# Transformer stack forward pass with banded attention, gated mixing and compressed attention

A Trainium2 kernel in raw Bass, and a series of changes to it. Each change is traced through the code, then its result is given.

SP streams weight pairs into `raw`, and GpSimd splits each unit into a high part `wh` and a low part `wl`, with `raw_in`, `split_done` and `unit_used` guarding the two slots. TensorE multiplies the units with split activations into eight PSUM banks, first through `DEPTH` layers of feed-forward, `mixer1` and feed-forward. A second block follows, with 18 projection units that rotate through `B[4]` to `B[7]`, a loop over `NKV` head groups and a last feed-forward. ScalarE applies activation functions and copies high parts, while VectorE evacuates banks, normalises, computes low parts and updates `x`. Every order between engines comes from counted semaphores.

## The inputs

The reference program's inputs, by name, type and shape:

~~~text
x: float32 [1, 512, 1024]
positions: int32 [1, 512]
ffn1_norm: float32 [2, 1024]
ffn1_w_gate: float32 [2, 1024, 2816]
ffn1_w_up: float32 [2, 1024, 2816]
ffn1_w_down: float32 [2, 2816, 1024]
mix_norm: float32 [2, 1024]
w_in: float32 [2, 1024, 2560]
pool_w: float32 [2, 4, 64, 64]
pool_scale: float32 [2, 256]
w_out: float32 [2, 1024, 1024]
ffn2_norm: float32 [2, 1024]
ffn2_w_gate: float32 [2, 1024, 2816]
ffn2_w_up: float32 [2, 1024, 2816]
ffn2_w_down: float32 [2, 2816, 1024]
final_norm: float32 [1024]
norm_mix_w_2: float32 [1, 1024]
w_in_2: float32 [1, 1024, 2328]
gmlp_norm_w_2: float32 [1, 512]
gmlp_ws_2: float32 [1, 8, 128, 128]
gmlp_bs_2: float32 [1, 8, 128]
cmp_pos_k_2: float32 [1, 32, 64]
cmp_pos_v_2: float32 [1, 32, 64]
cmp_k_w1_2: float32 [1, 2048, 256]
cmp_k_w2_2: float32 [1, 256, 64]
cmp_v_w1_2: float32 [1, 2048, 256]
cmp_v_w2_2: float32 [1, 256, 64]
gate_b_2: float32 [1, 24]
out_norm_a_w_2: float32 [1, 512]
out_norm_b_w_2: float32 [1, 512]
w_o_2: float32 [1, 1024, 1024]
norm_ffn_w_2: float32 [1, 1024]
w_gate_2: float32 [1, 1024, 2816]
w_up_2: float32 [1, 1024, 2816]
w_down_2: float32 [1, 2816, 1024]
final_norm_w_2: float32 [1024]
~~~

## The kernel

This version passes the check below. Parts that the changes do not touch are left out, as marked.

~~~python
from contextlib import ExitStack
import numpy as np
import concourse.bass as bass
from concourse import mybir
F32 = mybir.dt.float32
F32R = mybir.dt.float32r
I32 = mybir.dt.int32
ALU = mybir.AluOpType
ACT = mybir.ActivationFunctionType
P = 128
T = 512
D = 1024
KT = D // P
DEPTH = 2
DFF = 2816
FT = DFF // P
NQ = T // P
HD = 64
EPS = 1e-6
SCALE = HD ** -0.5
NEG = -1e30
POOL_W = 256
PAIRS = 6
WINDOWS = (2, 4, 8, 16)
PAD = 8
POOL_OPS = 4 + 10
NKV = 2
NCMP = (T - 32) // 16 + 1
CH = 256
NGATE = 24
SLABS = 16
U_FFN = 3 * FT
U_PROJ = 2 + 3 * PAIRS
U_OUT = KT
U_LAYER = 2 * U_FFN + U_PROJ + U_OUT
U_PROJ2 = 18
U_BLOCK2 = DEPTH * U_LAYER
U_ALL = U_BLOCK2 + U_PROJ2 + U_OUT + U_FFN
ORDER2 = [12, 13, 4, 5, 6, 7, 0, 1, 2, 3, 14, 16, 15, 17, 8, 9, 10, 11]
HEAD_ORDER = np.r_[0:8, 16:40, 8:16, 40:64]
ROPE_READS = 5
LAG2 = 3
TILES2 = (3, 0, 2, 1)
def shape_constants():
    p = np.arange(P)[:, None]
    c = np.arange(T + 384)[None, :]
    d = c - 384 - p
    count = (np.abs(d) <= 64) * 1 + ((d % 4 == 0) & (np.abs(d) <= 256)) + (d % 16 == 0)
    band = np.where(count > 0, np.log(np.maximum(count, 1)) / SCALE, NEG)
    tri = np.where(c[:, :T] - 384 <= p, 0.0, NEG)
    tq = (np.arange(NQ)[None, :, None] * P + np.arange(P)[:, None, None])
    seen = (16 * np.arange(NCMP)[None, None, :] + 31) <= tq
    pos = np.arange(T)
    inv = np.zeros((P, 2, T))
    for g, w in enumerate(WINDOWS):
        lo = np.maximum(pos - w // 2, 0)
        hi = np.minimum(pos + w - 1 - w // 2, T - 1)
        inv[64 * (g % 2):64 * (g % 2) + 64, g // 2, :] = 1.0 / (hi - lo + 1)
    dim = np.tile(HEAD_ORDER, 2)
    freq = np.where(dim < 16, np.float32(500000.0) ** (-(2 * (dim % 8)).astype(np.float32) / np.float32(16)), 0.0)
    cols = np.stack([freq, dim < 16, dim >= 16, (dim < 8) * 1.0 - ((dim >= 8) & (dim < 16))], 1)
    out = {
        "c_band": band, "c_tri": tri, "c_cmpbias": np.where(seen, 0.0, NEG), "c_cmpseen": seen,
        "c_ident": np.eye(P), "c_ones": np.ones((P, P)), "c_invcount": inv,
        "c_causal": p <= np.arange(P)[None, :], "c_rope": cols,
    }
    return {k: np.ascontiguousarray(v.astype(np.float32)) for k, v in out.items()}
def build(nc, d):
    ctx = ExitStack()
    with ctx:
        def sem(name):
            return ctx.enter_context(nc.semaphore(name))
        def sb(name, shape, dt=F32, at=ctx):
            return at.enter_context(nc.sbuf_tensor(name, shape, dt))
# ... lines 75 to 162 left out
        def svt(t):
            return shifted[:, t % 2, :].rearrange("p (c n) -> p c n", c=NQ)
# ... lines 165 to 185 left out
        srec2 = sb("srec2", [P, 2, 2], at=attn2)
        coef2 = sb("coef2", [P, 2, 2], at=attn2)
        cmax = sb("cmax", [P, NQ], at=attn2)
        cden = sb("cden", [P, NQ], at=attn2)
        attn2.close()
        mix2.close()
        B = [ctx.enter_context(nc.psum_tensor(f"bank{i}", [P, T], F32)) for i in range(8)]
        raw_in = [sem("raw_in0"), sem("raw_in1")]
        x_in = [sem("x_in0"), sem("x_in1")]
        gains_in = sem("gains_in")
        const_in = sem("const_in")
        const2_in = sem("const2_in")
        pos_in = sem("pos_in")
        w1k_in = sem("w1k_in")
        w1v_in = sem("w1v_in")
        out_done = sem("out_done")
        split_begun = sem("split_begun")
        hi_split = sem("hi_split")
        split_done = sem("split_done")
        unit_used = sem("unit_used")
        x_done = sem("x_done")
        sq_done = sem("sq_done")
        sq_used = sem("sq_used")
        ss_done = sem("ss_done")
        xh_done = sem("xh_done")
        xl_done = sem("xl_done")
        mean_done = sem("mean_done")
        root_done = sem("root_done")
        rstd_done = sem("rstd_done")
        layer_set = sem("layer_set")
        gu_evac = sem("gu_evac")
# ... lines 217 to 310 left out
        N_CONST = 5
        N_CONST2 = 14
        STAGED = 4
        LOW_PARTS = 7
        LAYER_COPIES = 3
        block = ctx.enter_context(nc.Block())
        @block.sync
        def _(sp):
            sp.dma_start(posi[:, :], d["positions"].to_broadcast([P, T])).then_inc(pos_in, 16)
            sp.dma_start(ropecol[:, :], d["c_rope"]).then_inc(pos_in, 16)
            sp.dma_start(x[:, 0:4, :], d["x"][:, 0:4, :]).then_inc(x_in[0], 16)
            def load_pair(pair, e, first):
                if not first:
                    sp.wait_ge(split_done, pair * 2 - 2)
                sp.dma_start(raw[:, e, :, :], d["stream"][pair]).then_inc(raw_in[e], 16)
            load_pair(0, 0, True)
            sp.dma_start(x[:, 4:8, :], d["x"][:, 4:8, :]).then_inc(x_in[1], 16)
            load_pair(1, 1, True)
            with sp.Fori(1, U_BLOCK2 // 4 + 1) as i:
                for e in range(2):
                    load_pair(i * 2 + e, e, False)
            sp.wait_ge(x_done, 8 * 8)
            for dst, name in ((wst, "ws_2"), (causal, "c_causal"), (tri, "c_tri"), (cmpbias, "c_cmpbias"),
                              (cmpseen, "c_cmpseen"), (wg, "wg_2"), (gateb, "gate_b_2"), (vec2, "vec_2"),
                              (poscol, "pos_2"), (w2v, "w2v_2")):
                sp.dma_start(dst[tuple([slice(None)] * len(dst.shape))], d[name]).then_inc(const2_in, 16)
            for half in range(2):
                sp.dma_start(w2k[:, :, HD * half:HD * half + HD], d["w2k_2"]).then_inc(const2_in, 16)
                sp.dma_start(bsb[HD * half:HD * half + HD, :, :],
                             d["bs_2"][half:half + 1].to_broadcast([HD, 4, P])).then_inc(const2_in, 16)
            sp.dma_start(w1[:, :, :], d["w1k_2"]).then_inc(w1k_in, 16)
            for e in range(2):
                load_pair((U_BLOCK2 // 4 + 1) * 2 + e, e, False)
            sp.wait_ge(hid_mm, 1)
            sp.dma_start(w1[:, :, :], d["w1v_2"]).then_inc(w1v_in, 16)
            with sp.Fori(U_BLOCK2 // 4 + 2, U_ALL // 4) as i:
                for e in range(2):
                    load_pair(i * 2 + e, e, False)
            sp.wait_ge(fin_done, KT)
            sp.dma_start(d["out"], x[:, :, :]).then_inc(out_done, 16)
            sp.wait_ge(out_done, 16)
        @block.gpsimd
        def _(pool):
            with pool.Fori(0, U_ALL // 4) as i:
                for e in range(2):
                    for h in range(2):
                        u = i * 4 + (2 * e + h)
                        if h == 0:
                            pool.wait_ge(raw_in[e], i * 16 + 16)
                        pool.wait_ge(unit_used, u + 1)
                        nc.gpsimd.nop().then_inc(split_begun, 1)
                        src = raw[:, e, h, :].rearrange("p (k n) -> p k n", k=8)
                        nc.gpsimd.tensor_scalar(wh[:, h, :, :], src, 1.0, 1.0, ALU.mult, ALU.mult)\
                            .then_inc(hi_split, 1)
                        pool.wait_ge(hi_split, u + 1)
                        nc.gpsimd.tensor_tensor(wl[:, h, :, :], src, wh[:, h, :, :].bitcast(F32),
                                                ALU.subtract).then_inc(split_done, 1)
        @block.tensor
        def _(pe):
# ... lines 370 to 375 left out
            def split_product(bank, slot, k, rh, rl, start, stop):
                mm = nc.tensor.matmul(bank, wh[:, slot, k, :], rh, start=start, stop=False)
                mm = nc.tensor.matmul(bank, wh[:, slot, k, :], rl, start=False, stop=False)
                return nc.tensor.matmul(bank, wl[:, slot, k, :], rh, start=False, stop=stop)
            def square_sum(prep, m, bank):
                pe.wait_ge(sq_done, prep * 8 + (m + 1))
                nc.tensor.matmul(bank[:, :], ones[:, :], sq[:, m % 4, :], start=(m == 0), stop=(m == KT - 1))\
                    .then_inc(sq_used, 1)
            def sum_of_sums(prep, bank):
                pe.wait_ge(const_in, 16 * N_CONST)
                pe.wait_ge(sq_used, prep * 8 + 12)
                nc.tensor.matmul(bank[:, :], ones[:, :], rstd[:, :], start=True, stop=True).then_inc(ss_done, 1)
            def first_unit(ready, u, bank):
                pe.wait_ge(split_done, u + 1)
                for k in range(KT):
                    pe.wait_ge(xl_done, ready * 8 + (k + 1))
                    mm = split_product(bank[:, :], 0, k, xh[:, k, :], xl[:, k, :], k == 0, k == KT - 1)
                mm.then_inc(unit_used, 1)
            def unit_blocks(u, slot, bank, ks, hi=xh, lo=xl):
                for k in ks:
                    if k == 0:
                        pe.wait_ge(split_done, u + 1)
                    mm = split_product(bank[:, :], slot, k, hi[:, k, :], lo[:, k, :], k == 0, k == KT - 1)
                if ks[-1] == KT - 1:
                    mm.then_inc(unit_used, 1)
            def feed_forward(n, prep, ready, u0):
                first_unit(ready, u0, B[0])
                for j in range(1, 4):
# ... lines 404 to 406 left out
                with pe.Fori(1, FT // 2) as i:
                    for j in range(4):
                        pe.wait_ge(gu_evac, i * 4 + (n * 2 * FT + (j - 3)))
                        unit_blocks(i * 4 + (u0 + j), j % 2, B[j], range(KT))
                def down(f, f0, at, first, last):
                    h, lo = acth[:, at, :], actl[:, at, :]
                    if not isinstance(at, int):
# ... lines 414 to 430 left out
            def mixer1(l):
# ... lines 432 to 437 left out
                def turn_back(pair):
                    pe.wait_ge(otok_done, pair + 2)
                    for i in range(NQ):
                        tr = nc.tensor.transpose(B[6][:, i * P:(i + 1) * P],
                                                 otok[:, 2 * i:2 * i + 2, :].rearrange("p h d -> p (h d)"), ident[:, :])
                    tr.then_inc(ot_done, 1)
                def pair_steps(j, e, more):
# ... lines 445 to 449 left out
                    def fill(count):
                        for n, k in [work.pop(0) for _ in range(count if more else 0)]:
                            if k == 0:
                                pe.wait_ge(proj_read, l * U_PROJ + j * 3 + (4 + n))
                            unit_blocks(u + n, (slot + n) % 2, B[(slot + n) % 2], [k])
                    def scores(s):
# ... lines 456 to 462 left out
                        nc.tensor.matmul(B[(5, 2)[s % 2]][:, :], qs[h:h + HD, e, a, i:i + P], kl[h:h + HD, e, :],
                                         start=False, stop=True).then_inc(s_done, 1)
                    def turn(s):
                        pe.wait_ge(exp_done, step0 + (s + 1))
# ... lines 467 to 512 left out
                    fill(1)
                    values(7)
                    fill(2)
                    if more:
                        turn_back(pair)
                with pe.Fori(0, 2) as it:
                    for e in range(2):
                        pair_steps(it * 2 + e, e, True)
                pair_steps(4, 0, True)
                pair_steps(5, 1, False)
                def out_blocks(m, ks_):
                    unit_blocks(u0 + (U_PROJ + m), m % 2, B[m], ks_, mh1, ml1)
                pe.wait_ge(ml_done, l * 8 + 8)
                out_blocks(0, range(KT - 1))
                turn_back(l * PAIRS + 5)
                out_blocks(1, range(KT - 1))
                pe.wait_ge(ml_done, l * 8 + 9)
                out_blocks(0, [KT - 1])
                out_blocks(1, [KT - 1])
                for m in range(2, KT):
                    out_blocks(m, range(KT))
            with pe.Fori(0, DEPTH) as l:
                feed_forward(l * 2, l * 3, l * 3, l * U_LAYER)
                mixer1(l)
                feed_forward(l * 2 + 1, l * 3 + 2, l * 3 + 2, l * U_LAYER + (U_FFN + U_PROJ + U_OUT))
            for m in range(KT):
                square_sum(6, m, B[0])
            u0 = U_BLOCK2
            first_unit(6, u0, B[4])
            unit_blocks(u0 + 1, 1, B[5], range(KT))
            sum_of_sums(7, B[0])
            def gate_products():
                pe.wait_ge(wg_done, 1)
                for k in range(KT):
# ... lines 547 to 551 left out
            def gate_turn():
                pe.wait_ge(gate_b, 1)
                pe.wait_ge(cmp_done, 3)
                for i in range(NQ):
                    tr = nc.tensor.transpose(B[0][:, NGATE * i:NGATE * (i + 1)], qall[0:NGATE, 0, i * P:(i + 1) * P],
                                             ident[0:NGATE, 0:NGATE])
                tr.then_inc(gate_tr, 1)
            def sum_squares2(n, src, bank):
                for t in range(4):
                    pe.wait_ge(sq2_done, 4 * n + t + 1)
                    mm = nc.tensor.matmul(bank[:, :], ones[:, :], src[:, t, :], start=(t == 0), stop=(t == 3))
                mm.then_inc(ss2_done, 1)
            def hidden(which, bank):
                pe.wait_ge(blk_done, 4 * which + 4)
                pe.wait_ge((w1k_in, w1v_in)[which], 16)
                for s in range(SLABS):
                    mm = nc.tensor.matmul(bank[0:NKV * NCMP, 0:CH], blk[:, which, s, :], w1[:, s, :],
                                          start=(s == 0), stop=(s == SLABS - 1))
                mm.then_inc(hid_mm, 1)
            def hidden_turn(which, bank):
                pe.wait_ge(hid_gelu, which + 1)
                for m in range(2):
                    tr = nc.tensor.transpose(bank[:, CH + HD * m:CH + HD * m + NKV * NCMP],
                                             hidt[0:NKV * NCMP, which, P * m:P * (m + 1)],
                                             ident[0:NKV * NCMP, 0:NKV * NCMP])
                tr.then_inc(hid_tr, 1)
            def compressed_keys():
                pe.wait_ge(hid_done, 1)
                for m in range(2):
                    mm = nc.tensor.matmul(B[2][:, 0:NKV * NCMP], w2k[:, m, :], hid[:, 0, m, :],
                                          start=(m == 0), stop=(m == 1))
                mm.then_inc(cmp_mm, 1)
# ... lines 584 to 613 left out
            def token_values(n):
                pe.wait_ge(evac2, 13 + n)
                pe.wait_ge(gt_done, 3 + n)
                for kt in range(NQ):
                    tr = nc.tensor.transpose(B[1 + 2 * n][:, kt * P:(kt + 1) * P], vs2[:, n, kt * P:(kt + 1) * P],
                                             ident[:, :])
                tr.then_inc(v2_mm, 1)
            between = {
                3: [lambda: hidden(0, B[3])],
# ... lines 623 to 632 left out
            for n in range(2, U_PROJ2):
                if n >= 4:
                    pe.wait_ge(evac2, n - 3)
                unit_blocks(u0 + n, n % 2, B[4 + n % 4], range(KT))
                for product in between.get(n, ()):
                    product()
            def turn2_(g, s):
                i = TILES2[s % 4]
                G = g * 16 + s
# ... lines 642 to 648 left out
            def compressed_scores(g, hh):
                h = HD * (hh % 2)
                pe.wait_ge(cpt_done, g * 4 + (hh + 1))
                for i in range(NQ):
                    o = B[5][:, (NCMP + 1) * i:(NCMP + 1) * (i + 1)]
                    nc.tensor.matmul(o, qs2[:, hh, i * P:(i + 1) * P], kch[:, :], start=True, stop=False)
                    mm = nc.tensor.matmul(o, qs2[h:h + HD, hh, i * P:(i + 1) * P], kcl[h:h + HD, :],
                                          start=False, stop=True)
                mm.then_inc(cs_done, 1)
            def compressed_turn(g, hh):
                pe.wait_ge(cp_done, g * 4 + (hh + 1))
                for i in range(NQ):
                    tr = nc.tensor.transpose(B[5][0:NCMP, i * P:(i + 1) * P], scc[:, i, :], ident[:, :])
                tr.then_inc(ctr_done, 1)
            def values2(g, s):
                hh, i = s // 4, TILES2[s % 4]
                h = HD * (hh % 2)
                G = g * 16 + s
                if s % 8 == 0:
                    pe.wait_ge(o2_done, g * 2 + (s // 8 + 1))
                if s == 0:
                    pe.wait_ge(staged, (g + 1) * STAGED)
                if s % 4 == 0:
                    pe.wait_ge(cpt_done, g * 4 + (hh + 2))
                pe.wait_ge(pte2_done, G * 2 + 4)
                o = B[7][h:h + HD, i * P:(i + 1) * P]
                for c in range(2):
                    for kt in range(i + 1):
                        nc.tensor.matmul(o, vst[:, c, kt, :], pt2[:, s % 2, c, kt * P:(kt + 1) * P],
                                         start=(c == 0 and kt == 0), stop=False)
                nc.tensor.matmul(o, vcst[0:NCMP, :], ptc[0:NCMP, hh % 2, i * P:(i + 1) * P],
                                 start=False, stop=True).then_inc(pv2_done, 1)
            pe.wait_ge(mean2, 2)
            with pe.Fori(0, NKV) as g:
                pe.wait_ge(lo2_done, g * LOW_PARTS + 4)
                compressed_scores(g, 0)
                for s in range(16):
                    hh, i, par = s // 4, TILES2[s % 4], s % 2
                    h = HD * (hh % 2)
                    n = P * (i + 1)
                    if s % 4 == 0 and s > 0:
                        pe.wait_ge(lo2_done, g * LOW_PARTS + (4 + hh))
                    pe.wait_ge(t2_done, g * 32 + (2 * s + 2))
                    for c in range(2):
                        o = B[1 + 2 * c + par][:, 0:n]
                        nc.tensor.matmul(o, qs2[:, hh, i * P:(i + 1) * P], kh2[:, c, 0:n], start=True, stop=False)
                        mm = nc.tensor.matmul(o, qs2[h:h + HD, hh, i * P:(i + 1) * P], kl2[h:h + HD, c, 0:n],
                                              start=False, stop=True)
                    mm.then_inc(s2_done, 1)
                    if s == 1:
# ... lines 699 to 710 left out
                    values2(g, s - LAG2 - 1)
            sum_squares2(2, gu, B[5])
            for m in range(2):
                unit_blocks(u0 + (U_PROJ2 + m), m % 2, B[m], range(4), mh2, ml2)
            for k in range(4, KT):
                pe.wait_ge(ml2_done, k + 1)
                unit_blocks(u0 + U_PROJ2, 0, B[0], [k], mh2, ml2)
            unit_blocks(u0 + (U_PROJ2 + 1), 1, B[1], range(4, KT), mh2, ml2)
            for m in range(2, KT):
                unit_blocks(u0 + (U_PROJ2 + m), m % 2, B[m], range(KT), mh2, ml2)
            feed_forward(4, 8, 7, u0 + (U_PROJ2 + U_OUT))
            for m in range(KT):
                square_sum(9, m, B[0])
        @block.scalar
        def _(act):
            for dst, name in ((gains, "gains"), (poolw, "poolw"), (poolscale, "poolscale")):
                act.dma_start(dst[tuple([slice(None)] * len(dst.shape))], d[name]).then_inc(gains_in, 16)
            for dst, name in ((ones, "c_ones"), (ident, "c_ident"), (gains2, "gains2"), (band, "c_band"),
                              (invcount, "c_invcount")):
                act.dma_start(dst[tuple([slice(None)] * len(dst.shape))], d[name]).then_inc(const_in, 16)
            act.nop().then_inc(pte_done, 2)
            act.nop().then_inc(pte2_done, 2)
            act.nop().then_inc(cpt_done, 1)
            def squares(prep, m):
                act.wait_ge(x_done, prep * 8 + (m + 1))
                act.wait_ge(sq_used, prep * 8 + (m + 1))
                nc.scalar.activation(sq[:, m % 4, :], x[:, m, :], ACT.Square).then_inc(sq_done, 1)
            def root(prep):
                act.wait_ge(mean_done, prep + 1)
                nc.scalar.activation(rstd[:, :], rstd[:, :], ACT.Sqrt).then_inc(root_done, 1)
            def prepare(prep, gains_of):
                for m in range(KT):
                    act.wait_ge(x_done, prep * 8 + (m + 1))
                    nc.scalar.activation(xh[:, m, :], x[:, m, :], ACT.Identity, scale=gains_of(m))\
# ... lines 745 to 750 left out
            def feed_forward(n):
                with act.Fori(0, FT // 2) as i:
                    for e in range(2):
                        act.wait_ge(gu_evac, i * 4 + (n * 2 * FT + (2 * e + 1)))
                        nc.scalar.activation(gn[:, e, :], gn[:, e, :], ACT.Silu).then_inc(silu_done, 1)
            def high_q(pair, e):
                act.wait_ge(rope_done, pair * 2 + 1)
                for a in range(2):
                    r = slice(HD * a, HD * (a + 1))
                    nc.scalar.activation(qs[r, e, a, :], qk[r, 0, :], ACT.Copy).then_inc(qk_hi, 1)
            def high_k(pair, e):
                act.wait_ge(rope_done, pair * 2 + 2)
                for a in range(2):
                    for b in (a, 1 - a):
                        nc.scalar.activation(ks[HD * b:HD * (b + 1), e, a, :], qk[HD * a:HD * (a + 1), 1, :], ACT.Copy)\
                            .then_inc(qk_hi, 1)
            def mixer1(l):
                high_q(l * PAIRS, 0)
                high_k(l * PAIRS, 0)
                def pair_steps(j, e, more):
                    pair = l * PAIRS + j
                    step0 = pair * 8
                    def copy_turn(s):
                        act.wait_ge(tr_done, step0 + (s + 5))
                        act.wait_ge(pv_done, step0 + (s + 1))
                        nc.scalar.activation(pt[:, s % 2, :], B[(3, 4)[s % 2]][:, :], ACT.Copy).then_inc(pte_done, 1)
                    for s in range(8):
                        if s >= 2:
# ... lines 779 to 783 left out
                        if s == 2:
                            act.wait_ge(vt_done, pair + 1)
                            nc.scalar.activation(vtok[:, e, :, :], B[6][:, :].rearrange("p (k n) -> p k n", k=NQ),
                                                 ACT.Copy).then_inc(vtok_done, 1)
                        if s == 5 and more:
                            high_q(pair + 1, 1 - e)
# ... lines 790 to 799 left out
                with act.Fori(0, 2) as it:
                    for e in range(2):
                        pair_steps(it * 2 + e, e, True)
                        act.nop().then_inc(out_turn, 1)
                        nc.scalar.activation(mh1[:, bass.ds(it * 2 + (2 + e), 1), :].rearrange("p a t -> p (a t)"),
                                             B[6][:, :], ACT.Copy).then_inc(mh_done, 1)
                for j in (4, 5):
                    pair_steps(j, j % 2, j == 4)
                    nc.scalar.activation(mh1[:, 2 + j, :], B[6][:, :], ACT.Copy).then_inc(mh_done, 1)
            act.wait_ge(trig, 4)
            nc.scalar.activation(sin[:, :], sin[:, :], ACT.Sin).then_inc(trig_act, 1)
# ... lines 811 to 824 left out
            def gelu(n, buf):
                act.wait_ge(gelu_in, n + 1)
                nc.scalar.activation(buf, buf, ACT.Gelu_apprx_tanh).then_inc(gelu_done, 1)
            def root_of(n):
                act.wait_ge(mean2, n + 1)
                nc.scalar.activation(rstd2[:, :], rstd2[:, :], ACT.Sqrt).then_inc(root2, 1)
            def hidden(which, bank):
                act.wait_ge(hid_mm, which + 1)
                nc.scalar.activation(hidt[0:NKV * NCMP, which, :], bank[0:NKV * NCMP, 0:CH], ACT.Gelu_apprx_tanh)\
                    .then_inc(hid_gelu, 1)
            def hidden_copy(which, bank):
                act.wait_ge(hid_tr, which + 1)
                nc.scalar.activation(hid[:, which, :, :],
                                     bank[:, CH:CH + 2 * HD].rearrange("p (m n) -> p m n", m=2)[:, :, 0:NKV * NCMP],
                                     ACT.Copy).then_inc(hid_done, 1)
            gelu(0, gv[:, 0, :])
            hidden(0, B[3])
# ... lines 842 to 846 left out
            hidden_copy(0, B[3])
            gelu(4, gu[:, 0, :])
            gelu(5, gu[:, 1, :])
            hidden(1, B[1])
            root_of(0)
            gelu(6, gu[:, 2, :])
            hidden_copy(1, B[1])
            gelu(7, gu[:, 3, :])
            act.wait_ge(gate_a, 1)
            nc.scalar.activation(qall[0:NGATE, 0, :], qall[0:NGATE, 0, :], ACT.Sigmoid, bias=gateb[:, 0:1])\
                .then_inc(gate_b, 1)
            for t in range(4):
                act.wait_ge(gt_mm, t + 1)
                nc.scalar.activation(gvtok[:, t, :, :], B[1 + 2 * (t % 2)][:, :].rearrange("p (c n) -> p c n", c=NQ),
                                     ACT.Copy).then_inc(gt_done, 1)
            def normed(n, src, scratch, base):
                for t in range(4):
                    if n == 1:
                        act.wait_ge(a_done, t + 1)
                    nc.scalar.activation(scratch[:, t, :], src[:, t, :], ACT.Square).then_inc(sq2_done, 1)
                if n == 1:
                    for c in range(2):
                        act.wait_ge(v2_mm, c + 1)
                        nc.scalar.activation(vall[:, c, :, :], B[1 + 2 * c][:, :].rearrange("p (k n) -> p k n", k=NQ),
                                             ACT.Copy).then_inc(v2_done, 1)
                root_of(n)
                for t in range(4):
                    act.wait_ge(norm_mul, 4 * (n - 1) + t + 1)
                    nc.scalar.activation(mh2[:, base + t, :], src[:, t, :], ACT.Copy).then_inc(mh2_done, 1)
            normed(1, gu, oall, 0)
            def copy_turn2(g, s):
                G = g * 16 + s
                n = P * (TILES2[s % 4] + 1)
                act.wait_ge(tr2_done, G + 5)
                act.wait_ge(pv2_done, G + 1)
                for c, bank in ((0, B[6]), (1, B[0])):
                    nc.scalar.activation(pt2[:, s % 2, c, 0:n], bank[:, 0:n], ACT.Copy).then_inc(pte2_done, 1)
            def compressed_exp(g, hh):
                act.wait_ge(ct_done, g * 4 + (hh + 1))
                nc.scalar.activation(scc[:, :, :], scc[:, :, :], ACT.Exp, scale=SCALE).then_inc(ce_done, 1)
            def compressed_copy(g, hh):
                act.wait_ge(ctr_done, g * 4 + (hh + 2))
                if hh >= 2:
                    act.wait_ge(pv2_done, g * 16 + (4 * (hh - 1) + 2))
                nc.scalar.activation(ptc[0:NCMP, hh % 2, :], B[5][0:NCMP, :], ACT.Copy).then_inc(cpt_done, 1)
            with act.Fori(0, NKV) as g:
                act.wait_ge(evac2, U_PROJ2)
                act.wait_ge(cmp_done, 3)
                act.wait_ge(t2_done, g * 32 + 4)
                act.nop().then_inc(stage_open, 1)
                nc.scalar.activation(kch[:, :], kcall[:, bass.ds(g, 1), :].rearrange("p a t -> p (a t)"), ACT.Copy)\
                    .then_inc(hi2_done, 1)
                for n in range(2):
                    nc.scalar.activation(kh2[:, n, :], kdup[:, n, bass.ds(g, 1), :].rearrange("p a t -> p (a t)"),
                                         ACT.Copy).then_inc(hi2_done, 1)
                for hd in range(4):
                    r = slice(HD * (hd % 2), HD * (hd % 2 + 1))
                    nc.scalar.activation(qs2[r, hd, :], qall[r, bass.ds(g * 2 + hd // 2, 1), :]
                                         .rearrange("p a t -> p (a t)"), ACT.Copy).then_inc(hi2_done, 1)
                compressed_exp(g, 0)
                for s in range(16):
                    n = P * (TILES2[s % 4] + 1)
                    if s >= LAG2:
# ... lines 910 to 931 left out
        def _(dve):
            V = nc.vector
# ... lines 934 to 940 left out
            TURN = 6.283185307179586
# ... lines 942 to 944 left out
            MAGIC = 12582912.0
            PI = 3.1415925
            a, k = sin, cos
            V.tensor_copy(a[:, :], posi[:, :]).then_inc(trig, 1)
            dve.wait_ge(trig, 1)
            V.tensor_scalar(a[:, :], a[:, :], ropecol[:, 0:1], None, ALU.mult).then_inc(trig, 1)
            dve.wait_ge(trig, 2)
            V.tensor_scalar(k[:, :], a[:, :], 1.0 / TURN, MAGIC, ALU.mult, ALU.add).then_inc(tables_done, 1)
            dve.wait_ge(tables_done, 1)
            V.tensor_scalar(k[:, :], k[:, :], -MAGIC, None, ALU.add).then_inc(tables_done, 1)
            for n, c in enumerate((C1, C2, C3)):
                dve.wait_ge(tables_done, 2 + n)
                V.scalar_tensor_tensor(a[:, :], k[:, :], -c, a[:, :], ALU.mult, ALU.add).then_inc(tables_done, 1)
            dve.wait_ge(tables_done, 5)
            V.tensor_scalar(a[:, :], a[:, :], PI, -PI, ALU.min, ALU.max).then_inc(trig, 1)
            dve.wait_ge(trig, 3)
            V.tensor_scalar(k[:, :], a[:, :], TURN / 4, None, ALU.add).then_inc(trig, 1)
            dve.wait_ge(trig, 4)
            V.tensor_scalar(cosr[:, :], k[:, :], PI, -TURN, ALU.is_gt, ALU.mult).then_inc(trig, 1)
            dve.wait_ge(trig, 5)
            V.tensor_tensor(k[:, :], k[:, :], cosr[:, :], ALU.add).then_inc(trig, 1)
            dve.wait_ge(trig, 6)
            V.tensor_scalar(k[:, :], k[:, :], PI, -PI, ALU.min, ALU.max).then_inc(trig, 1)
            for half in range(2):
                dve.wait_ge(x_in[half], 16)
                dve.nop().then_inc(x_done, KT // 2)
            dve.wait_ge(gains_in, 16 * 3)
            dve.wait_ge(trig_act, 2)
            V.tensor_scalar(cos[:, :], cos[:, :], ropecol[:, 1:2], ropecol[:, 2:3], ALU.mult, ALU.add)\
                .then_inc(tables_done, 1)
            V.tensor_scalar(sin[:, :], sin[:, :], ropecol[:, 3:4], None, ALU.mult).then_inc(tables_done, 1)
            dve.wait_ge(tables_done, 7)
            def inverse_rms(prep, bank):
                V.tensor_scalar(rstd[:, :], bank[:, :], 1.0 / D, EPS, ALU.mult, ALU.add).then_inc(mean_done, 1)
                dve.wait_ge(root_done, prep + 1)
                V.reciprocal(rstd[:, :], rstd[:, :]).then_inc(rstd_done, 1)
                dve.wait_ge(rstd_done, prep + 1)
            def norm(prep, number, bank):
                dve.wait_ge(sq_done, prep * 8 + 2)
                V.tensor_tensor(rstd[:, :], sq[:, 0, :], sq[:, 1, :], ALU.add).then_inc(sq_used, 2)
                for m in range(2, KT):
                    dve.wait_ge(sq_done, prep * 8 + (m + 1))
                    dve.wait_ge(sq_used, prep * 8 + (m + 4))
                    V.tensor_tensor(rstd[:, :], rstd[:, :], sq[:, m % 4, :], ALU.add).then_inc(sq_used, 1)
                dve.wait_ge(ss_done, number + 1)
                inverse_rms(prep, bank)
            def low_part(ready, m, g):
                dve.wait_ge(xh_done, ready * 8 + (m + 1))
                V.scalar_tensor_tensor(xl[:, m, :], x[:, m, :], g, xh[:, m, :].bitcast(F32), ALU.mult, ALU.subtract)\
                    .then_inc(xl_done, 1)
            def update(m, factor, sem_, value):
                dve.wait_ge(sem_, value)
                V.scalar_tensor_tensor(x[:, m, :], B[m][:, :], factor, x[:, m, :], ALU.mult, ALU.add)\
                    .then_inc(x_done, 1)
            def updates(factor, done, ready=None, g=None):
                for m in range(KT):
                    update(m, factor, *done(m))
                    if g is not None and m >= 1:
                        low_part(ready, m - 1, g(m - 1))
                if g is not None:
                    low_part(ready, KT - 1, g(KT - 1))
            def feed_forward(n):
                def evacuate(f, e):
                    if not isinstance(f, int):
                        dve.wait_ge(act_done, f + (n * FT - 1))
                    for j, dst in ((0, gn), (1, un)):
                        dve.wait_ge(unit_used, f * 2 + (ffn_unit[0] + (j + 3)))
                        V.tensor_tensor(dst[:, e, :], B[2 * e + j][:, :], rstd[:, :], ALU.mult)\
                            .then_inc(gu_evac, 1)
                def finish(f, e, at):
                    h, lo = acth[:, at, :], actl[:, at, :]
                    if not isinstance(at, int):
# ... lines 1017 to 1033 left out
            def down_done(n, u0):
                return lambda m: (acc_done, n * 7 + (m + 1)) if m < KT - 1 else (unit_used, u0 + (U_FFN + 2))
            def mixer1(l):
# ... lines 1037 to 1041 left out
                dve.wait_ge(pool_step, ps + 2)
                def rope(pair, which, u, bank, part=None):
                    n = pair * 2 + which
                    if part != 1:
# ... lines 1046 to 1071 left out
                def v_out(pair, u, bank):
                    dve.wait_ge(unit_used, u + 3)
                    V.tensor_tensor(vraw[:, :], bank[:, :], rstd[:, :], ALU.mult).then_inc(v_evac, 1)
                    dve.wait_ge(v_evac, pair + 1)
                    dve.nop().then_inc(proj_read, 1)
# ... lines 1077 to 1090 left out
                E = PAD + T + PAD
# ... lines 1092 to 1107 left out
                def pair_steps(j, e, more, pooled=False):
# ... lines 1109 to 1112 left out
                    for s in range(8):
# ... lines 1114 to 1118 left out
                        V.tensor_tensor_reduce(sc[:, s % 4, :], B[(5, 2)[s % 2]][:, :], band[:, off:off + T], 1.0,
                                               -3.0e38, ALU.add, ALU.max, smax[:, s:s + 1]).then_inc(t_done, 1)
                        dve.wait_ge(t_done, step0 + (s + 3))
                        V.tensor_scalar(sneg[:, s:s + 1], smax[:, s:s + 1], -SCALE, None, ALU.mult)\
# ... lines 1123 to 1150 left out
                    if more:
                        v_out(pair + 1, u + 2, B[slot])
                def output(done, at):
                    h, lo = mh1[:, at, :], ml1[:, at, :]
                    if not isinstance(at, int):
                        h, lo = h.rearrange("p a t -> p (a t)"), lo.rearrange("p a t -> p (a t)")
                    dve.wait_ge(mh_done, done)
                    V.tensor_tensor(lo, B[6][:, :], h.bitcast(F32), ALU.subtract).then_inc(ml_done, 1)
                with dve.Fori(0, 2) as it:
# ... lines 1160 to 1205 left out
            def bank(n):
                dve.wait_ge(unit_used, u0 + n + 3)
                return B[4 + n % 4]
            def scaled(n, dst, last):
                V.tensor_tensor(dst, bank(n)[:, :], rstd[:, :], ALU.mult).then_inc(last, 1)
            def inverse_rms2(n, b, width):
                dve.wait_ge(ss2_done, n + 1)
                V.tensor_scalar(rstd2[:, :], b[:, :], 1.0 / width, EPS, ALU.mult, ALU.add).then_inc(mean2, 1)
                dve.wait_ge(root2, n + 1)
                V.reciprocal(rstd2[:, :], rstd2[:, :]).then_inc(rstd2_done, 1)
                dve.wait_ge(rstd2_done, n + 1)
            def normalised_v():
                inverse_rms2(0, B[3], 512)
                for t in range(4):
                    dve.wait_ge(sq2_done, t + 1)
                    V.scalar_tensor_tensor(gv[:, t, :], gv[:, t, :], vec2[:, 0, t:t + 1], rstd2[:, :],
                                           ALU.mult, ALU.mult).then_inc(vn_done, 1)
            def gate_sums():
                dve.wait_ge(gate_mm, 1)
                V.tensor_tensor(qall[0:NGATE, 0, :], B[0][0:NGATE, :], rstd[0:NGATE, :], ALU.mult).then_inc(gate_a, 1)
            def gate_columns():
                dve.wait_ge(gate_tr, 1)
                V.tensor_copy(gates[:, :, :], B[0][:, 0:NQ * NGATE].rearrange("p (i n) -> p i n", i=NQ))\
                    .then_inc(gates_done, 1)
            def compressed_keys():
                dve.wait_ge(cmp_mm, 1)
                V.memset(kcall[:, :, NCMP:NCMP + 1], 0.0).then_inc(cmp_done, 1)
                V.tensor_copy(kcall[:, :, 0:NCMP], B[2][:, 0:NKV * NCMP].rearrange("p (a n) -> p a n", a=NKV))\
                    .then_inc(cmp_done, 1)
            def compressed_values():
                dve.wait_ge(cmp_mm, 2)
                V.tensor_copy(vcall[0:NCMP, :, :], B[0][0:NCMP, 0:NKV * HD].rearrange("p (a n) -> p a n", a=NKV))\
                    .then_inc(cmp_done, 1)
            def gated(t):
                dve.wait_ge(gelu_done, 8)
# ... lines 1241 to 1247 left out
            def normed(n, src, base):
                for t in range(4):
                    V.scalar_tensor_tensor(src[:, t, :], src[:, t, :], vec2[:, n, t:t + 1], rstd2[:, :],
                                           ALU.mult, ALU.mult).then_inc(norm_mul, 1)
                for t in range(4):
                    dve.wait_ge(norm_mul, 4 * (n - 1) + t + 1)
                    dve.wait_ge(mh2_done, 4 * (n - 1) + t + 1)
                    V.tensor_tensor(ml2[:, base + t, :], src[:, t, :], mh2[:, base + t, :].bitcast(F32), ALU.subtract)\
                        .then_inc(ml2_done, 1)
# ... lines 1257 to 1311 left out
            def wide(v):
                return v.rearrange("p (i a) -> p i a", a=1).to_broadcast([P, NQ, NCMP])
            def compressed_max(g, hh):
                H = g * 4 + hh
# ... lines 1316 to 1323 left out
            def compressed_normalise(g, hh):
                H = g * 4 + hh
# ... lines 1326 to 1335 left out
            with dve.Fori(0, NKV) as g:
# ... lines 1337 to 1343 left out
                def low_queries(hd):
                    a = hd % 2
                    r, o = slice(HD * a, HD * (a + 1)), slice(HD * (1 - a), HD * (2 - a))
                    dve.wait_ge(hi2_done, g * LOW_PARTS + (hd + 4))
                    V.tensor_tensor(qs2[o, hd, :], qall[r, bass.ds(g * 2 + hd // 2, 1), :].rearrange("p a t -> p (a t)"),
                                    qs2[r, hd, :].bitcast(F32), ALU.subtract).then_inc(lo2_done, 1)
# ... lines 1350 to 1359 left out
                def normalise2(s):
                    i, par, hh = TILES2[s % 4], s % 2, s // 4
                    n = P * (i + 1)
                    G = g * 16 + s
# ... lines 1364 to 1372 left out
                def output2(t2, done):
                    dve.wait_ge(pv2_done, done)
                    V.tensor_scalar(oall[:, bass.ds(g * 2 + t2, 1), :].rearrange("p a t -> p (a t)"), B[7][:, :],
                                    1.0, None, ALU.mult).then_inc(o2_done, 1)
                for s in range(16):
# ... lines 1378 to 1380 left out
                    G = g * 16 + s
# ... lines 1382 to 1419 left out
    def cols(w, c):
        return w[:, c:c + P].reshape(8, P, P).transpose(1, 0, 2)
    units = []
    def ffn(g, u, dn):
        for f in range(FT):
            units.append(cols(g, f * P))
            units.append(cols(u, f * P))
        for f in range(FT):
            units.append(dn[f * P:(f + 1) * P].reshape(P, 8, P))
# ... lines 1429 to 1446 left out
    def tiles(v):
        v = v.reshape(*v.shape[:-1], -1, P)
        return np.moveaxis(v, -1, 0)
# ... lines 1450 to 1470 left out
def kernel(**inputs):
# ... lines 1472 to 1475 left out
    d = {k[3:]: nc.dram_tensor(k, v.shape, mybir.dt.from_np(v.dtype), kind="ExternalInput").ap()
         for k, v in arrays.items()}
    d["out"] = nc.dram_tensor("out_dram", (P, KT, T), F32, kind="ExternalOutput").ap()
# ... lines 1479 to 1483 left out
~~~

## The check

Each version is built for the chip and then run in the instruction-level simulator with its race detector on. The run must end, and the outputs must be finite and agree with the reference within bounds. A version can fail by a data race (a PSUM bank conflict among them), a semaphore race, a deadlock, NaN or inf, wrong values, a read of memory that it has not written, or a refusal by the build. The simulator fills memory that was never written with NaN and refuses most reads of bytes that still belong to an earlier tile.

## Change 1, to the kernel above

~~~diff
--- before.py
+++ after.py
@@ -39,6 +39,7 @@
 ORDER2 = [12, 13, 4, 5, 6, 7, 0, 1, 2, 3, 14, 16, 15, 17, 8, 9, 10, 11]
 HEAD_ORDER = np.r_[0:8, 16:40, 8:16, 40:64]
 ROPE_READS = 5
+WARM_PRODUCTS = 8
 LAG2 = 3
 TILES2 = (3, 0, 2, 1)
 def shape_constants():
@@ -198,7 +199,7 @@
         pos_in = sem("pos_in")
         w1k_in = sem("w1k_in")
         w1v_in = sem("w1v_in")
-        out_done = sem("out_done")
+        out_done = [sem(f"out_done{part}") for part in range(4)]
         split_begun = sem("split_begun")
         hi_split = sem("hi_split")
         split_done = sem("split_done")
@@ -346,9 +347,12 @@
             with sp.Fori(U_BLOCK2 // 4 + 2, U_ALL // 4) as i:
                 for e in range(2):
                     load_pair(i * 2 + e, e, False)
-            sp.wait_ge(fin_done, KT)
-            sp.dma_start(d["out"], x[:, :, :]).then_inc(out_done, 16)
-            sp.wait_ge(out_done, 16)
+            for part in range(4):
+                sp.wait_ge(fin_done, 2 * part + 2)
+                sp.dma_start(d["out"][:, 2 * part:2 * part + 2, :], x[:, 2 * part:2 * part + 2, :])\
+                    .then_inc(out_done[part], 16)
+            for part in range(4):
+                sp.wait_ge(out_done[part], 16)
         @block.gpsimd
         def _(pool):
             with pool.Fori(0, U_ALL // 4) as i:
@@ -525,10 +529,10 @@
                 pe.wait_ge(ml_done, l * 8 + 8)
                 out_blocks(0, range(KT - 1))
                 turn_back(l * PAIRS + 5)
-                out_blocks(1, range(KT - 1))
+                out_blocks(1, range(4))
                 pe.wait_ge(ml_done, l * 8 + 9)
                 out_blocks(0, [KT - 1])
-                out_blocks(1, [KT - 1])
+                out_blocks(1, range(4, KT))
                 for m in range(2, KT):
                     out_blocks(m, range(KT))
             with pe.Fori(0, DEPTH) as l:
@@ -680,6 +684,9 @@
                                  start=False, stop=True).then_inc(pv2_done, 1)
             pe.wait_ge(mean2, 2)
             with pe.Fori(0, NKV) as g:
+                pe.wait_ge(evac2, 15)
+                for _ in range(WARM_PRODUCTS):
+                    nc.tensor.matmul(B[6][:, :], ones[:, :], x[:, 0, :], start=True, stop=True)
                 pe.wait_ge(lo2_done, g * LOW_PARTS + 4)
                 compressed_scores(g, 0)
                 for s in range(16):
@@ -723,10 +730,9 @@
                 square_sum(9, m, B[0])
         @block.scalar
         def _(act):
-            for dst, name in ((gains, "gains"), (poolw, "poolw"), (poolscale, "poolscale")):
-                act.dma_start(dst[tuple([slice(None)] * len(dst.shape))], d[name]).then_inc(gains_in, 16)
-            for dst, name in ((ones, "c_ones"), (ident, "c_ident"), (gains2, "gains2"), (band, "c_band"),
-                              (invcount, "c_invcount")):
+            act.dma_start(gains[:, :, :, :], d["gains"]).then_inc(gains_in, 16)
+            for dst, name in ((ones, "c_ones"), (ident, "c_ident"), (band, "c_band"), (invcount, "c_invcount"),
+                              (poolw, "poolw"), (poolscale, "poolscale"), (gains2, "gains2")):
                 act.dma_start(dst[tuple([slice(None)] * len(dst.shape))], d[name]).then_inc(const_in, 16)
             act.nop().then_inc(pte_done, 2)
             act.nop().then_inc(pte2_done, 2)
@@ -859,16 +865,15 @@
                 act.wait_ge(gt_mm, t + 1)
                 nc.scalar.activation(gvtok[:, t, :, :], B[1 + 2 * (t % 2)][:, :].rearrange("p (c n) -> p c n", c=NQ),
                                      ACT.Copy).then_inc(gt_done, 1)
+            for n in range(2):
+                act.wait_ge(v2_mm, n + 1)
+                nc.scalar.activation(vall[:, n, :, :], B[1 + 2 * n][:, :].rearrange("p (k n) -> p k n", k=NQ), ACT.Copy)\
+                    .then_inc(v2_done, 1)
             def normed(n, src, scratch, base):
                 for t in range(4):
                     if n == 1:
                         act.wait_ge(a_done, t + 1)
                     nc.scalar.activation(scratch[:, t, :], src[:, t, :], ACT.Square).then_inc(sq2_done, 1)
-                if n == 1:
-                    for c in range(2):
-                        act.wait_ge(v2_mm, c + 1)
-                        nc.scalar.activation(vall[:, c, :, :], B[1 + 2 * c][:, :].rearrange("p (k n) -> p k n", k=NQ),
-                                             ACT.Copy).then_inc(v2_done, 1)
                 root_of(n)
                 for t in range(4):
                     act.wait_ge(norm_mul, 4 * (n - 1) + t + 1)
~~~

The change splits the output DMA, reorders `out_blocks`, adds matmuls into `B[6]`, moves `poolw` and `poolscale` from `gains_in` to `const_in`, and moves the `vall` copies ahead of `normed`. Two things are to be checked: whether every wait on `gains_in` and `const_in` matches the loads now counted there, and whether `v2_mm` can advance before ACT issues the squares of `normed`.

After the change `gains_in` counts one load, `gains`, worth 16. VectorE still executes `dve.wait_ge(gains_in, 16 * 3)`, which wants 48, and nothing else adds to it. `norm` and `low_part` are defined below that line, so none of their work is issued.

The rest stops in turn. `low_part` adds to `xl_done`, so `first_unit` on TensorE waits for count 1 and never reaches `mm.then_inc(unit_used, 1)`. GpSimd has filled both slots of `wh` with units 0 and 1 and waits for `unit_used` 3 at unit 2. SP, at `load_pair` of pair 3, wants `split_done` 4 and has 2. All of them wait on VectorE, whose count stays at 16: a deadlock.

`const_in` is a second fault: seven loads make 112, while `sum_of_sums` waits for 16 * `N_CONST` = 80, which does not cover all seven. It is met later, since `feed_forward` begins with `first_unit`. `v2_mm` comes from `token_values`, and the stall comes far earlier.

Verdict: it deadlocks.

Result: the version deadlocked.

~~~text
DeadlockException: Deadlock detected!
simulate(): machine quiescent with 11 timeline(s) still parked — deadlock:
  The program has branches, so an instruction said to be still to come may never run.
  Core 0: DVE is stuck at I-5681 (EventSemaphore, just before kernel.py:978): gains_in (Sem104) is 16 and must be >= 48. Everything found on this core that adds to it has run; ACT I-4502 (DMACopy, kernel.py:733) is the last in program order.
  Core 0: PL is stuck at I-186 (EventSemaphore, just before kernel.py:367): unit_used (Sem117) is 2 and must be >= 3. PE I-268 (Matmult, kernel.py:383) would add 1, but comes 30 instructions after I-224, where PE is stuck; 89 more instructions would add to it.
[cut]
~~~

## Change 2, to the kernel above

~~~diff
--- before.py
+++ after.py
@@ -891,7 +891,7 @@
                 nc.scalar.activation(ptc[0:NCMP, hh % 2, :], B[5][0:NCMP, :], ACT.Copy).then_inc(cpt_done, 1)
             with act.Fori(0, NKV) as g:
                 act.wait_ge(evac2, U_PROJ2)
-                act.wait_ge(cmp_done, 3)
+                act.wait_ge(cmp_done, 2)
                 act.wait_ge(t2_done, g * 32 + 4)
                 act.nop().then_inc(stage_open, 1)
                 nc.scalar.activation(kch[:, :], kcall[:, bass.ds(g, 1), :].rearrange("p a t -> p (a t)"), ACT.Copy)\
@@ -992,13 +992,13 @@
                 dve.wait_ge(xh_done, ready * 8 + (m + 1))
                 V.scalar_tensor_tensor(xl[:, m, :], x[:, m, :], g, xh[:, m, :].bitcast(F32), ALU.mult, ALU.subtract)\
                     .then_inc(xl_done, 1)
-            def update(m, factor, sem_, value):
+            def update(m, factor, sem_, value, first=0):
                 dve.wait_ge(sem_, value)
-                V.scalar_tensor_tensor(x[:, m, :], B[m][:, :], factor, x[:, m, :], ALU.mult, ALU.add)\
+                V.scalar_tensor_tensor(x[:, m, :], B[(m + first) % KT][:, :], factor, x[:, m, :], ALU.mult, ALU.add)\
                     .then_inc(x_done, 1)
-            def updates(factor, done, ready=None, g=None):
+            def updates(factor, done, ready=None, g=None, first=0):
                 for m in range(KT):
-                    update(m, factor, *done(m))
+                    update(m, factor, *done(m), first)
                     if g is not None and m >= 1:
                         low_part(ready, m - 1, g(m - 1))
                 if g is not None:
~~~

The change lowers the ACT wait before the `kch` copy from `cmp_done` 3 to 2 and gives `update` and `updates` a `first` argument, default 0, that offsets the bank read. Two things are to be checked: whether `cmp_done` at 2 means both writes of `kcall` are complete, and whether every call of `update` still pairs each `x` slice with the bank holding its product.

`compressed_keys` on VectorE waits for `cmp_mm` 1. Its `memset` of column `NCMP` adds one to `cmp_done`, and its `tensor_copy` of columns 0 to 30 adds the second. `compressed_values` waits for `cmp_mm` 2, writes `vcall` and adds the third. VectorE issues `compressed_keys` before `compressed_values` and its queue is strict FIFO, so counts 1 and 2 belong to the two writes of `kcall`, which is all that the `kch` copy reads. The third count covers `vcall`. TensorE still asks for it in `gate_turn` with `pe.wait_ge(cmp_done, 3)`, and `gate_columns` on VectorE waits for the `gate_tr` that `gate_turn` adds, so that order does not hang on the lowered wait.

`update` now reads `B[(m + first) % KT]`. `done(m)` supplies two values, as `down_done` shows, so the trailing `first` in `update(m, factor, *done(m), first)` lands in the new parameter. The diff touches no caller of `updates`, so `first` is 0. With `KT` = 8 and m from 0 to 7, (m + 0) % 8 is m, and each slice keeps its bank.

Verdict: it passes the check.

Result: the version passed the check.

## Change 3, to the kernel above

~~~diff
--- before.py
+++ after.py
@@ -678,7 +678,6 @@
                                          start=(c == 0 and kt == 0), stop=False)
                 nc.tensor.matmul(o, vcst[0:NCMP, :], ptc[0:NCMP, hh % 2, i * P:(i + 1) * P],
                                  start=False, stop=True).then_inc(pv2_done, 1)
-            pe.wait_ge(mean2, 2)
             with pe.Fori(0, NKV) as g:
                 pe.wait_ge(lo2_done, g * LOW_PARTS + 4)
                 compressed_scores(g, 0)
~~~

The change removes the tensor engine's wait for `mean2` to reach 2 ahead of the `NKV` attention loop. Two things are to be checked: whether the remaining waits place the read of the sum bank in `inverse_rms2` before the loop's first write to that bank, and whether they place the `vall` copies out of `B[1]` and `B[3]` before the loop's scores write those banks.

`inverse_rms2` reads its sum bank in the `tensor_scalar` that adds to `mean2`. On ScalarE, `normed(1, gu, oall, 0)` calls `root_of(1)`, which waits for `mean2` 2, and it stands ahead of the `NKV` loop. All seven `hi2_done` increments of a pass, one for `kch`, two for `kh2` and four for `qs2`, are issued inside that loop. On TensorE, `pe.wait_ge(lo2_done, g * LOW_PARTS + 4)` wants 4 at g = 0. Four of the seven `LOW_PARTS` are `low_queries`, so a count of 4 includes at least one of them, and each waits for `hi2_done` 4 or more. Passing `lo2_done` 4 therefore implies `mean2` 2, and every bank write of the loop comes behind it.

The scores write `B[1 + 2 * c + par]`, which for `par` 0 is `B[1]` and `B[3]`. The `vall` copies out of those banks are issued in `normed` before `root_of(n)`, thus before every `hi2_done` increment. ScalarE's queue is strict FIFO, as the Trainium skill's PSUM page states, so the same chain through `lo2_done` puts both copies ahead of the scores.

Verdict: it passes the check.

Result: the version passed the check.

## Change 4, to the kernel above

~~~diff
--- before.py
+++ after.py
@@ -39,6 +39,7 @@
 ORDER2 = [12, 13, 4, 5, 6, 7, 0, 1, 2, 3, 14, 16, 15, 17, 8, 9, 10, 11]
 HEAD_ORDER = np.r_[0:8, 16:40, 8:16, 40:64]
 ROPE_READS = 5
+WARM_PRODUCTS = 8
 LAG2 = 3
 TILES2 = (3, 0, 2, 1)
 def shape_constants():
@@ -198,7 +199,7 @@
         pos_in = sem("pos_in")
         w1k_in = sem("w1k_in")
         w1v_in = sem("w1v_in")
-        out_done = sem("out_done")
+        out_done = [sem(f"out_done{part}") for part in range(4)]
         split_begun = sem("split_begun")
         hi_split = sem("hi_split")
         split_done = sem("split_done")
@@ -346,9 +347,12 @@
             with sp.Fori(U_BLOCK2 // 4 + 2, U_ALL // 4) as i:
                 for e in range(2):
                     load_pair(i * 2 + e, e, False)
-            sp.wait_ge(fin_done, KT)
-            sp.dma_start(d["out"], x[:, :, :]).then_inc(out_done, 16)
-            sp.wait_ge(out_done, 16)
+            for part in range(4):
+                sp.wait_ge(fin_done, 2 * part + 2)
+                sp.dma_start(d["out"][:, 2 * part:2 * part + 2, :], x[:, 2 * part:2 * part + 2, :])\
+                    .then_inc(out_done[part], 16)
+            for part in range(4):
+                sp.wait_ge(out_done[part], 16)
         @block.gpsimd
         def _(pool):
             with pool.Fori(0, U_ALL // 4) as i:
@@ -525,10 +529,10 @@
                 pe.wait_ge(ml_done, l * 8 + 8)
                 out_blocks(0, range(KT - 1))
                 turn_back(l * PAIRS + 5)
-                out_blocks(1, range(KT - 1))
+                out_blocks(1, range(4))
                 pe.wait_ge(ml_done, l * 8 + 9)
                 out_blocks(0, [KT - 1])
-                out_blocks(1, [KT - 1])
+                out_blocks(1, range(4, KT))
                 for m in range(2, KT):
                     out_blocks(m, range(KT))
             with pe.Fori(0, DEPTH) as l:
@@ -680,6 +684,9 @@
                                  start=False, stop=True).then_inc(pv2_done, 1)
             pe.wait_ge(mean2, 2)
             with pe.Fori(0, NKV) as g:
+                pe.wait_ge(evac2, 15)
+                for _ in range(WARM_PRODUCTS):
+                    nc.tensor.matmul(B[6][:, :], ones[:, :], x[:, 0, :], start=True, stop=True)
                 pe.wait_ge(lo2_done, g * LOW_PARTS + 4)
                 compressed_scores(g, 0)
                 for s in range(16):
~~~

The change sends the output in four DMAs with separate `out_done` semaphores, reorders `out_blocks` in `mixer1`, and adds eight result-discarding matmuls into `B[6]` per `NKV` iteration after `evac2` reaches 15. Two things are to be checked: whether all earlier reads of `B[6]` are complete before those matmuls in both iterations, and whether the reordered `out_blocks` calls read each `mh1` and `ml1` block only after it is written.

Projection unit n uses `B[4 + n % 4]`, so `B[6]` holds units 2, 6, 10 and 14. The unit loop reuses a bank after `evac2` reaches `n - 3`; for n = 18 that rule gives 15 and names `B[6]`, which is exactly the new wait. Unit 14 has thus been read in the first pass. Inside the loop the reader of `B[6]` is `copy_turn2` on ScalarE, two `pte2_done` increments per step. `values2` at step 15 of the first pass waits for 15 * 2 + 4 = 34, the initial 2 plus 32, so all 16 copies are finished before TensorE enters the second pass.

The first call, `out_blocks(0, range(KT - 1))`, reads blocks 0 to 6 under `ml_done` `l * 8 + 8`. The changed `out_blocks(1, range(4))` reads blocks 0 to 3 under the same wait, and `range(4, KT)` runs after `l * 8 + 9`, which covers block 7. VectorE waits for `mh_done` before it adds to `ml_done`, so `mh1` is covered too.

Verdict: it passes the check.

Result: the version passed the check.
